# A change to a kernel

A Trainium2 kernel in Tile for eight cores. Each change is traced through the code before it is run; then its result is given, and at the end why.

## The inputs

From the reference program:

~~~python
D_MODEL = 1024
BATCH = 1
SEQ = 1024
DEPTH = 2
N_META = 16
NORM_EPS = 1e-6
SSM_D_INNER = 2 * D_MODEL
SSM_HEAD_DIM = 64
SSM_HEADS = SSM_D_INNER // SSM_HEAD_DIM
SSM_GROUPS = 4
SSM_HEADS_PER_GROUP = SSM_HEADS // SSM_GROUPS
SSM_STATE = 128
SSM_CONV = 4
SSM_CHUNK = 256
SSM_CONV_DIM = SSM_D_INNER + 2 * SSM_GROUPS * SSM_STATE
SSM_IN_DIM = SSM_D_INNER + SSM_CONV_DIM + SSM_HEADS
SB_HEAD_DIM = 64
SB_HEADS = D_MODEL // SB_HEAD_DIM
SB_WIDTH = SB_HEADS * SB_HEAD_DIM
SB_Q_BLOCK = 128
D_FF = 256 * ((8 * D_MODEL // 3 + 255) // 256)
FFN_CONV = 3
kernel_name = 'hybrid_ssd_stickbreaking_yoco'
_drawn_inputs = setup_float32
def setup_float32(seed: int = 0) -> dict:
    key = jax.random.key(0)
    ks = jax.random.split(key, 32)
    n_a = DEPTH // 2
    n_b = DEPTH - n_a
    f32 = jnp.float32
    def nrm(k, shape, scale):
        return jax.random.normal(k, shape, f32) * scale
    def gain(k, shape):
        return 1.0 + 0.02 * jax.random.normal(k, shape, f32)
    dt0 = jnp.exp(jax.random.uniform(ks[6], (n_a, SSM_HEADS), f32, np.log(1e-3), np.log(1e-1)))
    dt_bias = dt0 + jnp.log(-jnp.expm1(-dt0))
    return {
        'x': jax.random.normal(ks[0], (BATCH, SEQ, D_MODEL), f32),
        'meta_tokens': nrm(ks[1], (N_META, D_MODEL), 1.0),
        'ssd_norm': gain(ks[2], (n_a, D_MODEL)),
        'ssd_w_in': nrm(ks[3], (n_a, D_MODEL, SSM_IN_DIM), D_MODEL ** -0.5),
        'ssd_conv_w': nrm(ks[4], (n_a, SSM_CONV, SSM_CONV_DIM), SSM_CONV ** -0.5),
        'ssd_conv_b': nrm(ks[5], (n_a, SSM_CONV_DIM), 0.02),
        'ssd_dt_bias': dt_bias,
        'ssd_a_log': jnp.log(jax.random.uniform(ks[7], (n_a, SSM_HEADS), f32, 1.0, 16.0)),
        'ssd_d_skip': jax.random.uniform(ks[8], (n_a, SSM_HEADS), f32, 0.5, 1.5),
        'ssd_gate_norm': gain(ks[9], (n_a, SSM_D_INNER)),
        'ssd_w_out': nrm(ks[10], (n_a, SSM_D_INNER, D_MODEL), SSM_D_INNER ** -0.5),
        'kv_norm': gain(ks[11], (D_MODEL,)),
        'w_kv': nrm(ks[12], (D_MODEL, 2 * SB_WIDTH), D_MODEL ** -0.5),
        'sb_norm': gain(ks[13], (n_b, D_MODEL)),
        'sb_w_q': nrm(ks[14], (n_b, D_MODEL, SB_WIDTH), D_MODEL ** -0.5),
        'sb_w_o': nrm(ks[15], (n_b, SB_WIDTH, D_MODEL), SB_WIDTH ** -0.5),
        'ffn_norm': gain(ks[16], (DEPTH, D_MODEL)),
        'ffn_w_up': nrm(ks[17], (DEPTH, D_MODEL, 2 * D_FF), D_MODEL ** -0.5),
        'ffn_conv_w': nrm(ks[18], (DEPTH, FFN_CONV, 2 * D_FF), FFN_CONV ** -0.5),
        'ffn_conv_b': nrm(ks[19], (DEPTH, 2 * D_FF), 0.02),
        'ffn_w_down': nrm(ks[20], (DEPTH, D_FF, D_MODEL), D_FF ** -0.5),
        'final_norm': gain(ks[21], (D_MODEL,)),
    }
def setup_float32(seed=0):
    import zlib
    import numpy as np
    out = dict(_drawn_inputs(seed))
    spreads = {}
    factors = {'ssd_gate_norm': 3.409,
     'kv_norm': 6.223,
     'sb_norm': 8.0,
     'ffn_norm': 3.678,
     'ffn_conv_b': 3.706,
     'final_norm': 2.754}
    for name, (base, spread) in spreads.items():
        noise = np.random.default_rng([zlib.crc32(name.encode()), seed]).standard_normal(out[name].shape)
        drawn = base * np.exp(spread * noise) if base else spread * noise
        out[name] = jnp.asarray(drawn.astype(out[name].dtype))
    for name, factor in factors.items():
        out[name] = (out[name] * factor).astype(out[name].dtype)
    return out
def setup_inputs():
    return {k: jnp.asarray(v).astype(jnp.bfloat16) for k, v in setup_float32(0).items()}
~~~

## The kernel

This version passes the check below. Parts that the changes do not touch are left out, as marked.

~~~python
import concourse.bass as bass
from concourse import mybir
BF = mybir.dt.bfloat16
HF = mybir.dt.float16
F32 = mybir.dt.float32
I32 = mybir.dt.int32
A = mybir.AluOpType
F = mybir.ActivationFunctionType
AX = mybir.AxisListType
G8 = [list(range(8))]
# ... lines 11 to 19 stand in the diff
        "sb_w_q": (None, None, ALL),
        "sb_w_o": (None, None, ALL),
        "ffn_w_down": (None, None, ALL),
        "ffn_norm": (None, ALL),
        "final_norm": (ALL,),
    }
class Ev:
    def __init__(self, n=1):
        self.n, self.t = n, 0.0
# ... lines 29 to 31 left out
class Drv:
    LAT = 0.15
    def __init__(self, tokens):
        self.eng = {"PE": 0.0, "ACT": 0.0, "DVE": 0.0, "POOL": 0.0}
# ... lines 36 to 39 left out
        self.cur = None
    def add(self, gen, w=0.0, t=None):
        if t is None:
            t = self.cur.t if self.cur else 0.0
        self.tasks.append(Task(gen, w, t))
    def fire(self, ev, t=None):
        ev.n -= 1
        ev.t = max(ev.t, self.cur.t if t is None else t)
    def rel(self, name):
        self.tok[name].append(self.cur.t)
        self.tok[name].sort()
    def step(self, k):
        self.cur = k
# ... lines 53 to 58 left out
    def run(self):
# ... lines 60 to 63 left out
        while self.tasks:
# ... lines 65 to 102 left out
            _, k, start = best
# ... lines 104 to 111 left out
def op(e, c, tab=None, nd=False):
    return (e, c, tab, nd)
def acq(n, m=1):
    return ("acq", n, m)
def kernel(tc, ins, outs):
    nc = tc.nc
    out = outs[0]
    V, S, P, TE = nc.vector, nc.scalar, nc.gpsimd, nc.tensor
    from contextlib import ExitStack
    with ExitStack() as es:
        wp = es.enter_context(tc.sbuf_pool(name="wp", bufs=1, side="left"))
        kp = es.enter_context(tc.sbuf_pool(name="kp", bufs=2, side="left"))
        sp1c = tc.sbuf_pool(name="sp1", bufs=2, side="left")
        sp2c = tc.sbuf_pool(name="sp2", bufs=2, side="right")
        pools = {"sp1": sp1c.__enter__(), "sp2": sp2c.__enter__()}
        sp = pools["sp1"]
        pp = es.enter_context(tc.psum_pool(name="pp", bufs=1))
        def ps_mm():
            return pp.tile([128, 512], F32, name="ps_mm", tag="mm", bufs=4)
# ... lines 131 to 147 left out
        cw, cb = ins["ssd_conv_w"][0], ins["ssd_conv_b"]
# ... lines 149 to 159 left out
        S.dma_start(out=win[:, :, 256:512], in_=wi[:, :, bass.ds(pid_act * 256 + 2048, 256)])
        S.dma_start(out=win[:, :, 512:640], in_=wi[:, :, bass.ds((pid_act // 2) * 128 + 4096, 128)])
        S.dma_start(out=win[:, :, 640:768], in_=wi[:, :, bass.ds((pid_act // 2) * 128 + 4608, 128)])
# ... lines 163 to 170 left out
        S.dma_start(out=win[:, :, 768:772], in_=wi[:, :, bass.ds(pid_act * 4 + 5120, 4)])
        S.dma_start(out=win[:, :, 0:256], in_=wi[:, :, bass.ds(pid_act * 256, 256)])
# ... lines 173 to 204 left out
        def load_up(l, src):
            wu = wp.tile([128, 8, 704], BF, name=f"wup{l}", tag="wup", bufs=1)
            wup.append(wu)
            us = ins["ffn_w_up"][l].rearrange("(k p) n -> p k n", p=128)
# ... lines 209 to 222 left out
        tri = wp.tile([128, 128], F32, name="tri")
        P.affine_select(out=tri[:], in_=idf[:], compare_op=A.is_ge, fill=0.0, base=0, pattern=[[1, 128]], channel_multiplier=-1)
        P.affine_select(out=idf[:], in_=tri[:], compare_op=A.is_ge, fill=0.0, base=0, pattern=[[-1, 128]], channel_multiplier=1)
        idb = wp.tile([128, 128], BF, name="idb")
        V.tensor_copy(idb[:], idf[:])
        idh = wp.tile([128, 128], HF, name="idh")
        V.tensor_copy(idh[:], idf[:])
        onesf = wp.tile([128, 128], F32, name="onesf")
        V.memset(onesf[:], 1.0)
        mhalf = wp.tile([128, 4], F32, name="mhalf")
# ... lines 233 to 238 stand in the diff
        V.tensor_add(sel[:], sel[:], idf[:, 72:108])
        prmT = [wp.tile([128, 128], F32, name=f"prmT{i}") for i in range(3)]
        def prm_ready(i, n):
            ptb = ps_aux()[:].bitcast(BF)
            TE.transpose(ptb[:, 0:128], prms[i][:], idb[:])
            V.tensor_copy(prmT[i][:, 0:n], ptb[:, 0:n])
        def pc(key, off=0, n=1, w=128):
# ... lines 246 to 252 stand in the diff
        def prm_task(i, n):
            yield acq("aux")
            yield op("PE", 0.1)
            ptb = ps_aux()[:].bitcast(BF)
            TE.transpose(ptb[:, 0:128], prms[i][:], idb[:])
            yield op("DVE", 0.1)
            V.tensor_copy(prmT[i][:, 0:n], ptb[:, 0:n])
            D.rel("aux")
            D.fire(evp[i])
        class Stage:
            def __init__(self, n, stream):
                self.n, self.stream = n, stream
                self.open, self.done = Ev(), Ev(n)
            def enter(self, dsts):
                assert len(dsts) == self.n
                self.cm = tc.collective(replica_groups=G8, shared_outs=dsts, sems=len(dsts), stream=self.stream)
                self.cc = self.cm.__enter__()
                self.i = 0
            def leave(self):
                self.cm.__exit__(None, None, None)
            def send(self, dst, src, pat, us, ev):
                sem = self.cc.sems[self.i]
                self.i += 1
                n = self.cc.remote_dma_broadcast_einops(dst, src, remote_sem=sem, repeat=pat)
                self.cc.wait_inc(sem, n, acquire=[dst])
                t = max(D.cur.t + 0.3, D.dma) + us
                D.dma = t
                D.fire(ev, t + 1.2)
# ... lines 281 to 292 stand in the diff
                if i > 0:
                    yield stg[i - 1].done
# ... lines 295 to 320 stand in the diff
            yield stg[-1].done
            stg[-1].leave()
        def sumsq(sq_tiles, chunks, t0, eps, out):
            n = len(chunks)
            yield acq("aux")
            yield op("PE", 0.1 * n)
            ps = ps_aux()
            for i, c in enumerate(chunks):
                q0, q = CH[c]
                for j, sq in enumerate(sq_tiles):
                    TE.matmul(ps[0:q, i:i + 1], sq[:, q0 - t0:q0 - t0 + q], onesh[:], start=(j == 0), stop=(j == len(sq_tiles) - 1))
# ... lines 332 to 339 left out
        def rbroadcast(rcols, chunks):
            ps = ps_aux()
            t0 = CH[chunks[0]][0]
# ... lines 343 to 346 left out
        hT = wp.tile([128, T], F32, name="hT")
# ... lines 348 to 350 left out
        def x_task(c):
# ... lines 352 to 354 left out
            ss = kp.tile([128, 1], F32, name="ss0", tag="ss0")
# ... lines 356 to 364 left out
            xn = sp.tile([128, 1024], HF, name="xn", tag="xn")
# ... lines 366 to 391 left out
        def hT_task():
# ... lines 393 to 403 left out
            for c in range(8):
                TE.transpose(psx[:, c * 128:(c + 1) * 128], xo[:, c + 1, :], idb[:])
            yield op("DVE", 1.2)
            V.tensor_copy(hT[:, 16:T], psx[:, 0:1024])
            D.rel("aux")
            load_wout(uT[0:1, 0, T - 1:T])
        sp2 = pools["sp2"]
        xraw = [sp2.tile([128, T + 3], HF, name=f"xraw{j}", bufs=1) for j in range(4)]
        xc = [sp2.tile([128, T], HF, name=f"xc{j}", bufs=1) for j in range(4)]
        zs = sp2.tile([128, 2, T], HF, name="zs", bufs=1)
        for j in range(4):
# ... lines 415 to 420 stand in the diff
        dcol = wp.tile([128, 2], F32, name="dcol")
        asp = wp.tile([128, 108], BF, name="asp")
        are = wp.tile([128, 36], F32, name="are")
        arow = wp.tile([128, 128], BF, name="arow")
        ev_dt, ev_arow = Ev(), Ev()
        def dt_task():
            yield ev_win["b"]
            yield acq("aux")
# ... lines 429 to 447 left out
            S.activation(dte[:], dte[:], F.Ln, bias=1.0)
            yield op("DVE", 0.4)
            V.tensor_scalar(aneg[:], aneg[:], -1.0, None, A.mult)
            V.scalar_tensor_tensor(dt[:, 1:9, :], dtx[:, 1:9, :], 0.0, dte[:, 1:9, :], A.max, A.add)
            V.scalar_tensor_tensor(dt[0:16, 0, :], dtx[0:16, 0, :], 0.0, dte[0:16, 0, :], A.max, A.add)
            V.tensor_tensor(dta[:], dt[:], aneg[:].unsqueeze(1).to_broadcast([128, 9, 4]), A.mult)
            yield op("PE", 0.3)
            psa = psd[:, 128:256]
            TE.matmul(psa[:, 0:36], tri[:], dta[:].rearrange("p c e -> p (c e)"), start=True, stop=True)
            TE.matmul(psa[:, 36:72], onesf[:], dta[:].rearrange("p c e -> p (c e)"), start=True, stop=True)
            yield op("DVE", 0.7)
# ... lines 459 to 464 stand in the diff
            V.tensor_tensor(asp[:, 72:108], are[:], asp[:, 36:72], A.subtract)
            yield op("ACT", 0.2, "exp")
            S.activation(cd[:].rearrange("p c e -> p (c e)"), psa[:, 36:72], F.Exp)
            S.activation(dend[:], dend[:], F.Exp)
            D.fire(ev_dt)
            yield op("PE", 0.1)
            psr = psd[:, 256:512].bitcast(BF)
            TE.transpose(psr[0:108, 0:128], asp[:], idb[:])
            yield op("DVE", 0.15)
# ... lines 474 to 483 stand in the diff
                yield ev_u[c]
            yield ev_win["c" if j < 2 else "a" if j < 4 else "b"]
            i = j - 2
            if j >= 2:
                yield evp[1]
                yield acq("cv")
            yield acq("mm")
            yield op("PE", mmc(n, 8))
            ps = ps_mm()
            for k in range(8):
                TE.matmul(ps[:, 0:n], win16[:, k, j * 128:(j + 1) * 128], uT[:, k, t0:t0 + n], start=(k == 0), stop=(k == 7))
            D.fire(ev_in)
            if j < 2:
                yield op("ACT", 0.33, "silu")
                S.activation(zs[:, j, t0:t0 + n], ps[:, 0:n], F.Silu)
# ... lines 499 to 527 stand in the diff
            q0, q = CH[c]
            p = piece_of[c]
            tok = slice(q0, q0 + q)
            yield ev_dt
            for i in range(3):
                yield ev_xc[p][i]
            if c >= 3:
                yield ev_bd[c - 3]
            yield acq("aux")
            yield op("PE", 0.2)
            bank = ps_aux()
# ... lines 539 to 574 left out
        def chunk_b(c):
            q0, q = CH[c]
            p = piece_of[c]
            tok = slice(q0, q0 + q)
            yield ev_arow
            yield ev_xc[p][2]
            yield ev_xc[p][3]
            if c > 0:
                yield ev_bd[c - 1] if c == 1 else ev_bd[c - 2]
            yield acq("cb")
            yield acq("aux", 2)
            yield op("PE", 0.4)
            bct, bank = ps_aux(), ps_aux()
            bc = bct[:].rearrange("p (e l) -> p e l", e=4)
            for e in range(4):
                ce = c * 4 + e
# ... lines 591 to 614 stand in the diff
            yield ev_x[c]
            if c > 0:
                yield ev_a[c - 1]
                D.cur.t = max(D.cur.t, D.eng["POOL"] + 0.15)
            yield op("PE", 0.55)
            py = bank[:, 256:512].rearrange("p (j l) -> p j l", j=2)
            for e in range(4):
                o = py[64 * (e % 2):64 * (e % 2) + 64, e // 2, 0:q]
                TE.matmul(o, xdts[c][0:q, e, :], Gm[0:q, e, 0:q], start=True, stop=(c == 0))
                if c > 0:
                    TE.matmul(o, Sh[c - 1][:, e * 64:(e + 1) * 64], Ce[:, e, 0:q], start=False, stop=True)
            for j in range(2):
                yield ev_xc[p][j]
            yield op("DVE", 0.52)
            yv = sp2.tile([128, 2, 128], HF, name="yv", tag="yv")
            for j in range(2):
                V.scalar_tensor_tensor(yv[:, j, 0:q], xc[j][:, tok], dcol[:, j:j + 1], py[:, j, 0:q], A.mult, A.add)
            D.rel("aux")
            D.rel("cb")
            yield ev_z[p]
            yield op("DVE", 0.2)
# ... lines 636 to 643 stand in the diff
            nch = len(chs)
            yield ev_b[p]
            yield stg[0].open
            yield acq("hg")
            sq = sp2.tile([128, 2, 272], HF, name="sqy", tag="sqy")
            yield op("ACT", 0.55)
            S.activation(sq[:, :, 0:n], yz[:, :, t0:t0 + n], F.Square, scale=512.0 ** -0.5)
            ss = kp.tile([128, nch], F32, name="ssg", tag=f"ssg{nch}")
            yield from sumsq([sq[:, 0, :], sq[:, 1, :]], chs, t0, EPS / 2, ss)
            yield op("POOL", 0.1)
# ... lines 654 to 660 left out
            yield op("POOL", 0.7)
            r = kp.tile([128, nch], F32, name="rg", tag=f"rg{nch}")
            P.tensor_tensor(r[:], stt[:, 0, :], mhalf[:, 0:nch], A.pow)
            yield acq("aux")
            yield op("PE", 0.5)
            pr = rbroadcast(r, chs)
            yield op("DVE", 0.8)
            hg = sp2.tile([128, 544], HF, name="hg", tag="hg")[:, 0:2 * n].rearrange("p (j f) -> p j f", j=2)
            for j in range(2):
# ... lines 670 to 679 stand in the diff
            nch = len(chs)
            yield acq("sq")
            sq = kp.tile([128, 272], HF, name="sqh", tag="sqh")
            yield op("ACT", 0.31)
            S.activation(sq[:, 0:n], hT[:, t0:t0 + n], F.Square, scale=1.0 / 32)
            ss = kp.tile([128, nch], F32, name="ssh", tag=f"ssh{nch}")
            yield from sumsq([sq], chs, t0, EPS / 8, ss)
            yield stg[k].open
            yield op("POOL", 0.1)
            e = Ev()
            sg = B[ssn][p]
            stg[k].send(sg, ss[:], "R p f -> S p R f", 0.05, e)
            yield e
            yield op("DVE", 0.1)
            st = kp.tile([128, nch], F32, name="sth", tag=f"sth{nch}")
            V.tensor_reduce(st[:], sg.rearrange("p r c -> p c r"), AX.X, A.add)
            yield op("POOL", 0.75)
            r = kp.tile([128, nch], F32, name="rh", tag=f"rh{nch}")
            P.tensor_tensor(r[:], st[:], mhalf[:, 0:nch], A.pow)
            yield acq("aux")
            yield op("PE", 0.5)
            pr = rbroadcast(r, chs)
            yield op("DVE", 0.41)
            uo = kp.tile([128, 272], HF, name="uo", tag="uo")
            if gain is None:
                V.tensor_tensor(uo[:, 0:n], hT[:, t0:t0 + n], pr[:, 0:n], A.mult)
            else:
# ... lines 707 to 713 stand in the diff
            yield ev_g[p]
            yield acq("mm")
            yield op("PE", mmc(n, 16))
            ps = ps_mm()
            for kt in range(16):
                TE.matmul(ps[:, 0:n], wout[:, kt, :], B["ya"][p][:, kt // 2, kt % 2, :], start=(kt == 0), stop=(kt == 15))
            yield op("DVE", 0.34)
# ... lines 721 to 727 stand in the diff
            yield ev_in
            yield ev_arow
            sp1c.__exit__(None, None, None)
            pools["ap1"] = es.enter_context(tc.sbuf_pool(name="ap1", bufs=2, side="left", reuse_waits="tile"))
            upb.extend(pools["ap1"].tile([128, T + 2], HF, name=f"upb{j}", bufs=1) for j in range(6))
# ... lines 733 to 735 left out
            D.fire(ev_ap1)
        def pool2():
            yield ev_gate
            sp2c.__exit__(None, None, None)
            ap2 = pools["ap2"] = es.enter_context(tc.sbuf_pool(name="ap2", bufs=2, side="right", reuse_waits="tile"))
# ... lines 741 to 745 left out
            D.fire(ev_ap2)
            wq, wo = W["qkv"], W["o"]
            yield ev_upd[0][1]
# ... lines 749 to 752 left out
            nc.sync.dma_start(out=wq[:, :, 0, :], in_=ins["sb_w_q"][0].rearrange("(k p) n -> p k n", p=128))
            kvs = ins["w_kv"].rearrange("(k p) n -> p k n", p=128)
            nc.sync.dma_start(out=wq[:, :, 1, :], in_=kvs[:, :, bass.ds(pid_sp * 128, 128)])
# ... lines 756 to 770 stand in the diff
            j = h * 3 + jj
            ua = B[f"us{l}"][p]
            yield acq("mm")
            yield op("PE", mmc(n, 8))
            ps = ps_mm()
            for k in range(8):
                TE.matmul(ps[0:w_, 0:n], wup[l][:, k, h * 352 + jj * 128:h * 352 + jj * 128 + w_], ua[:, k, :], start=(k == 0), stop=(k == 7))
            D.fire(ev_upd[l][p])
            ap1 = pools["ap1"]
            t = ap1.tile([128, 272], F32, name="fcv", tag="fcv", bufs=6)
# ... lines 781 to 796 left out
        def up_pair(l, p, jj, hidbox, ev):
            t0, n = PIECES[p]
# ... lines 799 to 807 left out
            if not hidbox:
                yield acq("hid")
                if not hidbox:
                    hidbox.append(pools["ap1"].tile([128, 816], HF, name="hid", tag="hid", bufs=2)[:, 0:3 * n].rearrange("p (j f) -> p j f", j=3))
# ... lines 812 to 814 left out
            hid = hidbox[0]
            yield op("ACT", 0.32, "silu")
            sg = pools["ap1"].tile([128, 272], HF, name="fsg", tag="fsg", bufs=3)
            S.activation(sg[0:w_, 0:n], hold[0][0:w_, 0:n], F.Silu)
            yield op("DVE", 0.21)
            V.tensor_tensor(hid[0:w_, jj, :], sg[0:w_, 0:n], hold[1][0:w_, 0:n], A.mult)
            D.rel("fp")
            D.fire(ev)
        def ffn(l, p):
            t0, n = PIECES[p]
            hidbox = []
            e = Ev(3)
            w0 = D.cur.w
# ... lines 828 to 837 stand in the diff
            yield acq("mm")
            ps = ps_mm()
            for R in range(8):
                if R % 2 == 0:
                    yield op("PE", mmc(n, 6), None, R < 6)
                for j in range(3):
                    w_ = 128 if j < 2 else 96
                    TE.matmul(ps[:, 0:n], wdn[l][0:w_, R, j, :], ha[0:w_, R, j, :], start=(R == 0 and j == 0), stop=(R == 7 and j == 2))
            yield op("DVE", 0.34)
            V.tensor_tensor(hT[:, t0:t0 + n], hT[:, t0:t0 + n], ps[:, 0:n], A.add)
            D.rel("mm")
            if l == 0:
# ... lines 850 to 858 stand in the diff
            yield ev_wq
            ua = B["hs"][p]
            yield acq("mm")
            yield op("PE", mmc(n, 8))
            ps = ps_mm()
            for k in range(8):
                TE.matmul(ps[:, 0:n], W["wq16"][:, k, m, :], ua[:, k, :], start=(k == 0), stop=(k == 7))
            if m == 0:
                yield op("ACT", 0.31)
                S.copy(W["qT"][:, t0:t0 + n], ps[:, 0:n])
                D.rel("mm")
                D.fire(ev_q[p])
            else:
                yield op("DVE", 0.35)
# ... lines 873 to 879 stand in the diff
        def v_task(c):
            q0, q = CH[c]
            p = piece_of[c]
            t0, n = PIECES[p]
            yield ev_us["q"][p]
            yield ev_wq
            ua = B["hs"][p]
            yield acq("aux")
            yield op("PE", mmc(128, 8))
            ps = ps_aux()
            for k in range(8):
                TE.matmul(ps[0:q, 0:128], ua[:, k, q0 - t0:q0 - t0 + q], W["wq16"][:, k, 2, :], start=(k == 0), stop=(k == 7))
            yield op("DVE", 0.2)
            V.tensor_copy(W["vt"][0:q, c, :], ps[0:q, 0:128])
            D.rel("aux")
            D.fire(ev_v[c])
        def at_unit(c, hd, po, ev):
            q0, q = CH[c]
            p = piece_of[c]
            L = q0 + q
            ap2 = pools["ap2"]
# ... lines 901 to 907 stand in the diff
                yield op("PE", mmc(sn))
                ps = ps_mm()
                TE.matmul(ps[0:q, 0:sn], qT[hp, q0:q0 + q], kT[hp, s0:s0 + sn], start=True, stop=True)
                yield op("ACT", 0.09 + sn * 0.000833, "sig")
                S.activation(keep[0:q, s0:s0 + sn], ps[0:q, 0:sn], F.Sigmoid, scale=-0.125)
                D.rel("mm")
# ... lines 914 to 926 stand in the diff
                yield op("PE", 0.07 * len(bs))
                ptw = ps_aux()[:].bitcast(HF).rearrange("p (b t) -> p b t", b=8)
                for b in bs:
                    k0, kn = CH[b]
                    TE.transpose(ptw[0:kn, b - b0, 0:q], wt[0:q, k0:k0 + kn], idh[0:q, 0:q])
                yield op("ACT", 0.2 + len(bs) * 0.107)
                if b0 == 0:
                    S.copy(wT[0:16, 0, 0:q], ptw[0:16, 0, 0:q])
                    if len(bs) > 1:
                        S.copy(wT[:, 1:len(bs), 0:q], ptw[:, 1:len(bs), 0:q])
                else:
                    S.copy(wT[:, b0:b0 + len(bs), 0:q], ptw[:, 0:len(bs), 0:q])
                D.rel("aux")
            yield op("PE", 0.07 * (c + 1))
            for b in range(c + 1):
                k0, kn = CH[b]
                TE.matmul(po[hp, 0:q], vt[0:kn, b, hp], wT[0:kn, b, 0:q], start=(b == 0), stop=(b == c))
# ... lines 944 to 950 stand in the diff
            t0, n = PIECES[p]
            for i in range(p + 1):
                yield ev_k[i]
            yield ev_q[p]
            for b in range(c + 1):
                yield ev_v[b]
            if c == PCH[p][0]:
                yield acq("ot")
                ots[p] = pools["ap2"].tile([128, 272], HF, name="ot", tag="ot")
# ... lines 960 to 965 left out
            D.fire(ev_at[c])
            if c == PCH[p][0]:
                D.fire(ev_ot0[p])
            po = ps_aux()
            e = Ev(2)
            for hd in range(2):
                D.add(at_unit(c, hd, po, e), D.cur.w + 0.1 * hd)
            yield e
            yield op("ACT", 0.2)
            S.copy(ots[p][:, q0 - t0:q0 - t0 + q], po[:, 0:q])
# ... lines 976 to 989 stand in the diff
            yield op("PE", mmc(n, 8))
            ps = ps_mm()
            for k in range(8):
                TE.matmul(ps[:, 0:n], W["o"][:, k, :], B["oa"][p][:, k, :], start=(k == 0), stop=(k == 7))
# ... lines 994 to 1042 stand in the diff
                    yield op("DVE", 0.5)
                    V.tensor_scalar(fo[:, i, :], fsrc, r[:, i:i + 1], None, A.mult)
                nc.sync.dma_start(out=out[0, o0 + 128 * i:o0 + 128 * i + 128, :], in_=fo[:, i, :])
            D.rel("fo")
        def late():
            yield ev_u[8]
            late_params()
            load_up(0, uT[0:1, 0, T - 1:T])
            load_down(0, uT[0:1, 0, T - 1:T])
# ... lines 1052 to 1054 left out
        D.add(prm_task(1, 24), -1.0, 9.0)
        tx = [2.5, 3.5, 3.6, 4.6, 4.7, 9.0, 9.1, 10.0, 10.1]
        for c in range(9):
            D.add(x_task(c), 0.05 * c, tx[c])
# ... lines 1059 to 1088 stand in the diff
~~~

## The check

Each version is built for the chip and then run in the instruction-level simulator with its race detector on. The run must end, and the outputs must be finite and agree with the reference within bounds. A version can fail by a data race, a semaphore race, a deadlock, NaN or inf, wrong values, a read of memory that it has not written, or a refusal by the build. The simulator fills memory that was never written with NaN and refuses most reads of bytes that still belong to an earlier tile. Tile gives a tile its slot at its first write; tiles of one tag take their slots in the order in which the code first writes them, while other ready work may be reordered; a deadlock over slots is found when the kernel is built. The race detector takes semaphore waits and drains, with what follows from them, as order. Queue order serves between TensorE's matmuls and transposes, except in the row-tile case below; on another engine it does not order a compute instruction's write after an earlier compute instruction's read, whatever the distance. It also counts as data races, when nothing orders them, two engines on one PSUM bank and 32-partition quadrant, reads included; two matmuls from different row tiles of one tiling mode into one bank and quadrant; and two Pool instructions in which different Q7 cores both read or both write the same 16 partitions, the cores being counted from each operand's start partition. A wait on an engine's compute instruction covers its earlier compute instructions. Most reads of SBUF or PSUM bytes last written under another tensor's name are refused, padding included.

## Change 1, to the kernel above

~~~diff
--- before.py
+++ after.py
@@ -11,9 +11,11 @@
 ALL = ("core_a", "core_b", "hbm")
 T = 1040
 EPS = 1e-6
-PIECES = [(0, 272), (272, 256), (528, 256), (784, 256)]
+PIECES = [(0, 272), (272, 256), (528, 256), (784, 128), (912, 128)]
+NP = len(PIECES)
+LP = NP - 1
 CH = [(0, 16)] + [(16 + 128 * i, 128) for i in range(8)]
-PCH = [[0, 1, 2], [3, 4], [5, 6], [7, 8]]
+PCH = [[0, 1, 2], [3, 4], [5, 6], [7], [8]]
 def input_shard_spec():
     return {
         "ssd_w_out": (None, None, ALL),
@@ -233,6 +235,8 @@
         V.memset(mhalf[:], -0.5)
         onesh = wp.tile([128, 1], HF, name="onesh")
         V.memset(onesh[:], 1.0)
+        mneg = wp.tile([128, 128], BF, name="mneg")
+        V.tensor_scalar(mneg[:], tri[:], 1.0, 1e30, A.subtract, A.mult)
         sel = wp.tile([128, 36], BF, name="sel")
         V.tensor_copy(sel[:], idf[:, 0:36])
         V.tensor_add(sel[:], sel[:], idf[:, 36:72])
@@ -246,7 +250,7 @@
             ti, r0 = rows[key]
             return prmT[ti][0:w, r0 + off:r0 + off + n]
         es.enter_context(tc.manual_schedule(engines={mybir.EngineType.PE, mybir.EngineType.Activation, mybir.EngineType.DVE, mybir.EngineType.Pool}))
-        D = Drv({"mm": 4, "aux": 4, "xn": 2, "cv": 3, "ca": 2, "cb": 2, "hg": 2, "sq": 2, "uo": 2, "fp": 3, "hid": 2, "at": 2, "po": 2, "ot": 2, "fo": 2, "fh": 2})
+        D = Drv({"mm": 4, "aux": 4, "xn": 2, "cv": 2, "ca": 2, "cb": 2, "hg": 2, "sq": 2, "uo": 2, "fp": 3, "hid": 2, "at": 3, "po": 2, "ot": 2, "fo": 2, "fh": 2})
         evp = [Ev() for _ in range(3)]
         def mmc(n, k=1):
             return k * (n * 0.00052 + 0.002)
@@ -281,12 +285,28 @@
                 D.fire(self.done)
         def ssbuf(name, fs):
             return [wp.tile([128, 8 * f], F32, name=f"{name}{p}")[:].rearrange("p (r f) -> p r f", r=8) for p, f in enumerate(fs)]
-        NCH = [len(PCH[p]) for p in range(4)]
-        def bigs(j, name):
-            return [wp.tile([128, 6528], HF, name=name, tag="big", bufs=4)[:, 0:8 * j * PIECES[p][1]].rearrange("p (r j f) -> p r j f", r=8, j=j) for p in range(4)]
+        NCH = [len(PCH[p]) for p in range(NP)]
+        us_of = lambda us, n: us * n / 256.0
+        def halves(alloc, size, j):
+            def view(p):
+                n = PIECES[p][1]
+                if p < 3 or "t" not in box:
+                    box["t"] = alloc()
+                o = 0 if p < 4 else size // 2
+                if p < 3:
+                    t = box.pop("t")
+                else:
+                    t = box["t"]
+                return t[:, o:o + 8 * j * n]
+            box = {}
+            return view
+        def bigs(j, name, ps):
+            v = halves(lambda: wp.tile([128, 6528], HF, name=name, tag="big", bufs=4), 6528, j)
+            return [v(p).rearrange("p (r j f) -> p r j f", r=8, j=j) for p in ps]
         def uas(name):
-            return [wp.tile([128, 2176], HF, name=name, tag="ua", bufs=4)[:, 0:8 * PIECES[p][1]].rearrange("p (r f) -> p r f", r=8) for p in range(4)]
-        stg = [Stage(16, "a"), Stage(4, "b"), Stage(8, "a"), Stage(12, "b"), Stage(4, "a"), Stage(8, "b")]
+            v = halves(lambda: wp.tile([128, 2176], HF, name=name, tag="ua", bufs=4), 2176, 1)
+            return [v(p).rearrange("p (r f) -> p r f", r=8) for p in range(NP)]
+        stg = [Stage(5 * 2 + 4 * 2, "a"), Stage(5, "b"), Stage(12, "a"), Stage(13, "b"), Stage(5, "a"), Stage(12, "b")]
         B = {}
         def stages():
             for i, st in enumerate(stg):
@@ -295,26 +315,34 @@
                     stg[i - 1].leave()
                 if i == 0:
                     yield ev_u[8]
-                    B["sg1"], B["ya"] = ssbuf("sga", NCH), bigs(2, "ya")
+                    B["sg1"], B["ya"] = ssbuf("sga", NCH), bigs(2, "ya", range(NP))
                     B["sg2"], B["us0"] = ssbuf("sgb", NCH), uas("us")
-                    dsts = B["sg1"] + B["ya"] + B["sg2"] + B["us0"]
+                    dsts = B["sg1"] + B["ya"] + B["sg2"][:LP] + B["us0"][:LP]
                 elif i == 1:
                     yield ev_ap1
-                    dsts = B["ha0"] = bigs(3, "ha")
+                    B["ha0"] = bigs(3, "ha", range(3))
+                    dsts = B["ha0"] + B["sg2"][LP:] + B["us0"][LP:]
                 elif i == 2:
+                    for p in range(NP):
+                        yield ev_upd[0][p]
+                    B["ha0"] = B["ha0"] + bigs(3, "ha", range(3, NP))
                     B["sg3"], B["hs"] = ssbuf("sgc", NCH), uas("hs")
-                    dsts = B["sg3"] + B["hs"]
+                    dsts = B["ha0"][3:] + B["sg3"] + B["hs"]
                 elif i == 3:
-                    B["oa"] = [t[:, :, 0, :] for t in bigs(1, "oa")]
+                    B["oa"] = [t[:, :, 0, :] for t in bigs(1, "oa", range(NP))]
                     B["sg4"] = ssbuf("sgd", NCH)
-                    B["us1"] = [pools["ap2"].tile([128, 8, PIECES[p][1]], HF, name=f"u1_{p}", bufs=1)[:] for p in range(4)]
-                    dsts = B["oa"] + B["sg4"] + B["us1"]
+                    B["us1"] = [pools["ap2"].tile([128, 8, PIECES[p][1]], HF, name=f"u1_{p}", bufs=1)[:] for p in range(NP)]
+                    dsts = B["oa"] + B["sg4"][:LP] + B["us1"][:LP]
                 elif i == 4:
-                    dsts = B["ha1"] = bigs(3, "ha")
+                    B["ha1"] = bigs(3, "ha", range(3))
+                    dsts = B["ha1"] + B["sg4"][LP:] + B["us1"][LP:]
                 else:
-                    B["fa"] = [wp.tile([128, 2176], HF, name="fa", tag="ua", bufs=4)[:, 0:2048].rearrange("p (a r f) -> p a r f", a=2, r=8) for _ in range(4)]
-                    B["sg5"] = ssbuf("sge", [2] * 4)
-                    dsts = B["fa"] + B["sg5"]
+                    B["ha1"] = B["ha1"] + bigs(3, "ha", range(3, NP))
+                    nf = [len([c for c in PCH[p] if c > 0]) for p in range(NP)]
+                    v = halves(lambda: wp.tile([128, 2176], HF, name="fa", tag="ua", bufs=4), 2176, 1)
+                    B["fa"] = [v(p)[:, 0:1024 * nf[p]].rearrange("p (a r f) -> p a r f", a=nf[p], r=8) for p in range(NP)]
+                    B["sg5"] = ssbuf("sge", nf)
+                    dsts = B["ha1"][3:] + B["fa"] + B["sg5"]
                 yield op("POOL", 0.1)
                 st.enter(dsts)
                 D.fire(st.open, D.cur.t + 0.6)
@@ -415,6 +443,7 @@
             V.memset(xraw[j][:, 0:3], 0.0)
         yz = zs
         dt, dtx, dte, dta, acs, cd, dend = [wp.tile([128, 9, 4], F32, name=nm) for nm in ("dt", "dtx", "dte", "dta", "acs", "cd", "dend")]
+        nacs = wp.tile([128, 9, 4], F32, name="nacs")
         V.memset(dt[:], 0.0)
         V.memset(dtx[:], 0.0)
         aneg = wp.tile([128, 4], F32, name="aneg")
@@ -459,6 +488,7 @@
             acf = acs[:].rearrange("p c e -> p (c e)")
             V.tensor_copy(acf, psa[:, 0:36])
             V.tensor_tensor(dend[:].rearrange("p c e -> p (c e)"), psa[:, 36:72], acf, A.subtract)
+            V.tensor_scalar(nacs[:].rearrange("p c e -> p (c e)"), acf, -1.0, None, A.mult)
             V.tensor_copy(asp[:, 0:36], acf)
             V.tensor_tensor(are[:], acf, asp[:, 0:36], A.subtract)
             V.tensor_copy(asp[:, 36:72], are[:])
@@ -474,10 +504,10 @@
             V.tensor_copy(arow[0:108, :], psr[0:108, 0:128])
             D.rel("aux")
             D.fire(ev_arow)
-        ev_raw = [[Ev() for _ in range(4)] for _ in range(4)]
-        ev_xc = [[Ev() for _ in range(4)] for _ in range(4)]
-        ev_z = [Ev(2) for _ in range(4)]
-        ev_in = Ev(24)
+        ev_raw = [[Ev() for _ in range(4)] for _ in range(NP)]
+        ev_xc = [[Ev() for _ in range(4)] for _ in range(NP)]
+        ev_z = [Ev(2) for _ in range(NP)]
+        ev_in = Ev(6 * NP)
         def in_task(p, j):
             t0, n = PIECES[p]
             for c in PCH[p]:
@@ -499,29 +529,38 @@
                 D.rel("mm")
                 D.fire(ev_z[p])
                 return
-            yield op("ACT", 0.29)
+            yield op("ACT", 0.07 + n * 0.00083)
             S.copy(xraw[i][:, 3 + t0:3 + t0 + n], ps[:, 0:n])
+            D.rel("mm")
             D.fire(ev_raw[p][i])
-            t = sp2.tile([128, 272], F32, name="cvt", tag="cvt", bufs=3)
-            w = lambda k: pc(f"cw{i}", k)
-            yield op("ACT", 0.33)
-            S.activation(t[:, 0:n], ps[:, 0:n], F.Identity, bias=pc(f"cb{i}"), scale=w(3))
-            D.rel("mm")
             if p > 0:
                 yield ev_raw[p - 1][i]
-            for k in (2, 1, 0):
-                yield op("DVE", 0.4)
-                V.scalar_tensor_tensor(t[:, 0:n], xraw[i][:, k + t0:k + t0 + n], w(k), t[:, 0:n], A.mult, A.add)
-            yield op("ACT", 0.32, "silu")
-            S.activation(xc[i][:, t0:t0 + n], t[:, 0:n], F.Silu)
+            yield ev_cd[i]
+            yield acq("mm")
+            yield op("PE", mmc(n, 4))
+            ps = ps_mm()
+            for k in range(4):
+                TE.matmul(ps[:, 0:n], cdg[:, i, k, :], xraw[i][:, k + t0:k + t0 + n], start=(k == 0), stop=(k == 3))
+            yield op("ACT", 0.12 + n * 0.00083, "silu")
+            S.activation(xc[i][:, t0:t0 + n], ps[:, 0:n], F.Silu, bias=pc(f"cb{i}"))
+            D.rel("mm")
             D.rel("cv")
             D.fire(ev_xc[p][i])
+        cdg = sp.tile([128, 4, 4, 128], BF, name="cdg", bufs=1)
+        ev_cd = [Ev() for _ in range(4)]
+        def cd_task():
+            yield evp[1]
+            for i in range(4):
+                for k in range(4):
+                    yield op("DVE", 0.1)
+                    V.tensor_scalar(cdg[:, i, k, :], idb[:], pc(f"cw{i}", k), None, A.mult)
+                D.fire(ev_cd[i])
         Sf = wp.tile([128, 256], F32, name="Sf")
         Sh, xdts = {}, {}
-        piece_of = {c: p for p in range(4) for c in PCH[p]}
+        piece_of = {c: p for p in range(NP) for c in PCH[p]}
         ev_a = {c: Ev() for c in range(-1, 9)}
         ev_x = {c: Ev() for c in range(9)}
-        ev_b = [Ev(len(PCH[p])) for p in range(4)]
+        ev_b = [Ev(len(PCH[p])) for p in range(NP)]
         ev_a[-1].n = 0
         ev_bd = {c: Ev() for c in range(9)}
         def chunk_a(c):
@@ -591,24 +630,23 @@
                 TE.matmul(bc[:, e, 0:q], sel[0:108, ce:ce + 1].to_broadcast([108, 128]), arow[0:108, 0:q], start=True, stop=True)
             TE.matmul(bank[0:q, 0:q], xc[2][:, tok], xc[3][:, tok], start=True, stop=True)
             if c > 0:
-                yield op("ACT", 0.5, "exp", True)
+                yield op("ACT", 0.5, "exp")
                 Ec = sp2.tile([128, 4, 128], HF, name="Ec", tag="Ec")
                 S.activation(Ec[:, :, 0:q], bc[:, :, 0:q], F.Exp)
                 yield op("POOL", 1.15, None, True)
                 Ce = sp2.tile([128, 4, 128], HF, name="Ce", tag="Ce")
                 P.tensor_tensor(Ce[:, :, 0:q], Ec[:, :, 0:q], xc[3][:, tok].unsqueeze(1).to_broadcast([128, 4, q]), A.mult)
-            yield op("DVE", 1.0)
-            dd = sp2.tile([128, 4, 128], F32, name="dd", tag="dd")
+            yield op("PE", 0.3)
             for e in range(4):
-                V.tensor_scalar(dd[0:q, e, 0:q], bc[0:q, e, 0:q], acs[0:q, c, e:e + 1], 0.0, A.subtract, A.min)
-            D.rel("aux")
+                TE.matmul(bc[0:q, e, 0:q], idb[0:q, 0:q], mneg[0:q, 0:q], start=False, stop=True, skip_group_check=True)
             M = sp2.tile([128, 4, 128], HF, name="M", tag="M")
-            yield op("ACT", 0.52, "exp", True)
-            S.activation(M[0:q, :, 0:q], dd[0:q, :, 0:q], F.Exp)
-            yield op("DVE", 0.2)
+            yield op("DVE", 0.2, None, True)
             cbm = sp2.tile([128, 128], HF, name="cbm", tag="cbm")
-            V.tensor_tensor(cbm[0:q, 0:q], bank[0:q, 0:q], tri[0:q, 0:q], A.mult)
-            D.cur.t = max(D.cur.t, D.eng["ACT"] + 0.15)
+            V.tensor_copy(cbm[0:q, 0:q], bank[0:q, 0:q])
+            yield op("ACT", 0.8, "exp")
+            for e in range(4):
+                S.activation(M[0:q, e, 0:q], bc[0:q, e, 0:q], F.Exp, bias=nacs[0:q, c, e:e + 1])
+            D.rel("aux")
             yield op("DVE", 0.35)
             Gm = sp2.tile([128, 4, 128], HF, name="Gm", tag="Gm")
             V.tensor_tensor(Gm[0:q, :, 0:q], M[0:q, :, 0:q], cbm[0:q, 0:q].unsqueeze(1).to_broadcast([q, 4, q]), A.mult)
@@ -636,8 +674,8 @@
             V.tensor_tensor(yz[:, :, tok], yv[:, :, 0:q], zs[:, :, tok], A.mult)
             D.fire(ev_bd[c])
             D.fire(ev_b[p])
-        ev_g = [Ev() for _ in range(4)]
-        ev_gate = Ev(4)
+        ev_g = [Ev() for _ in range(NP)]
+        ev_gate = Ev(NP)
         def gate(p):
             t0, n = PIECES[p]
             chs = PCH[p]
@@ -670,10 +708,10 @@
                 V.scalar_tensor_tensor(hg[:, j, :], yz[:, j, t0:t0 + n], pc(f"gate{j}"), pr[:, 0:n], A.mult, A.mult)
             D.rel("aux")
             yield op("POOL", 0.1)
-            stg[0].send(B["ya"][p], hg, "R p j f -> S p R j f", 2.9, ev_g[p])
+            stg[0].send(B["ya"][p], hg, "R p j f -> S p R j f", us_of(2.9, n), ev_g[p])
             D.rel("hg")
             D.fire(ev_gate)
-        ev_us = {k: [Ev() for _ in range(4)] for k in (0, 1, "q")}
+        ev_us = {k: [Ev() for _ in range(NP)] for k in (0, 1, "q")}
         def send_h(p, gain, k, ssn, un, ev):
             t0, n = PIECES[p]
             chs = PCH[p]
@@ -707,7 +745,7 @@
                 V.scalar_tensor_tensor(uo[:, 0:n], hT[:, t0:t0 + n], gain, pr[:, 0:n], A.mult, A.mult)
             D.rel("aux")
             yield op("POOL", 0.1)
-            stg[k].send(B[un][p], uo[:, 0:n], "R p f -> S p R f", 1.5, ev)
+            stg[k].send(B[un][p], uo[:, 0:n], "R p f -> S p R f", us_of(1.5, n), ev)
             D.rel("sq")
         def w_out(p):
             t0, n = PIECES[p]
@@ -721,7 +759,7 @@
             V.tensor_tensor(hT[:, t0:t0 + n], hT[:, t0:t0 + n], ps[:, 0:n], A.add)
             D.rel("mm")
             yield evp[2]
-            yield from send_h(p, pc("gffn", 0), 0, "sg2", "us0", ev_us[0][p])
+            yield from send_h(p, pc("gffn", 0), 0 if p < LP else 1, "sg2", "us0", ev_us[0][p])
         ev_ap1, ev_ap2, ev_wq = Ev(), Ev(), Ev()
         upb, W = [], {}
         def pool1():
@@ -756,15 +794,15 @@
             nc.sync.dma_start(out=wq[:, :, 2, :], in_=kvs[:, :, bass.ds(pid_sp * 128 + 1024, 128)])
             nc.sync.dma_start(out=wo[:], in_=ins["sb_w_o"][0].rearrange("(k p) n -> p k n", p=128))
             wq16 = W["wq16"] = wq[:].bitcast(HF)
-            yield ev_upd[0][3]
+            yield ev_upd[0][LP]
             for k in range(8):
                 yield op("DVE", 0.3)
                 V.tensor_scalar(wq16[:, k, 0, :], wq[:, k, 0, :], pc("gq", k), None, A.mult)
                 V.tensor_scalar(wq16[:, k, 1:3, :], wq[:, k, 1:3, :], pc("gkv", k), None, A.mult)
             D.fire(ev_wq)
-        ev_up = [[[Ev() for _ in range(6)] for _ in range(4)] for _ in range(2)]
-        ev_upd = [[Ev(6) for _ in range(4)] for _ in range(2)]
-        ev_ha = [[Ev() for _ in range(4)] for _ in range(2)]
+        ev_up = [[[Ev() for _ in range(6)] for _ in range(NP)] for _ in range(2)]
+        ev_upd = [[Ev(6) for _ in range(NP)] for _ in range(2)]
+        ev_ha = [[Ev() for _ in range(NP)] for _ in range(2)]
         def up_half(l, p, jj, h, hold, ev):
             t0, n = PIECES[p]
             w_ = 128 if jj < 2 else 96
@@ -828,10 +866,10 @@
             for jj in range(3):
                 D.add(up_pair(l, p, jj, hidbox, e), w0 + 0.2 * jj)
             yield e
-            k = 1 if l == 0 else 4
+            k = (1 if l == 0 else 4) + (0 if p < 3 else 1)
             yield stg[k].open
             yield op("POOL", 0.1)
-            stg[k].send(B[f"ha{l}"][p], hidbox[0], "R p j f -> S p R j f", 4.4, ev_ha[l][p])
+            stg[k].send(B[f"ha{l}"][p], hidbox[0], "R p j f -> S p R j f", us_of(4.4, n), ev_ha[l][p])
             D.rel("hid")
             yield ev_ha[l][p]
             ha = B[f"ha{l}"][p]
@@ -850,9 +888,9 @@
                 yield from send_h(p, None, 2, "sg3", "hs", ev_us["q"][p])
             else:
                 yield from final(p)
-        ev_q, ev_k = [Ev() for _ in range(4)], [Ev() for _ in range(4)]
+        ev_q, ev_k = [Ev() for _ in range(NP)], [Ev() for _ in range(NP)]
         ev_v = [Ev() for _ in range(9)]
-        ev_oa = [Ev() for _ in range(4)]
+        ev_oa = [Ev() for _ in range(NP)]
         def qk_task(p, m):
             t0, n = PIECES[p]
             yield ev_us["q"][p]
@@ -873,7 +911,7 @@
                 V.tensor_copy(W["kT"][:, t0:t0 + n], ps[:, 0:n])
                 D.rel("mm")
                 D.fire(ev_k[p])
-                if p == 3:
+                if p == LP:
                     yield op("DVE", 0.1)
                     load_up(1, W["kT"][0:1, T - 1:T])
                     load_down(1, W["kT"][0:1, T - 1:T])
@@ -901,7 +939,7 @@
             qT, kT, vt = W["qT"], W["kT"], W["vt"]
             hp = slice(64 * hd, 64 * hd + 64)
             yield acq("at")
-            keep = ap2.tile([128, T], F32, name="keep", tag="keep")
+            keep = ap2.tile([128, T + 1], F32, name="keep", tag="keep", bufs=3)
             for s0 in range(0, L, 512):
                 sn = min(512, L - s0)
                 yield acq("mm")
@@ -914,13 +952,13 @@
             yield op("POOL", 0.25)
             P.affine_select(out=keep[0:q, q0:L], in_=keep[0:q, q0:L], compare_op=A.is_gt, fill=1.0, base=0, pattern=[[-1, q]], channel_multiplier=1)
             yield op("DVE", 0.1 + L * 0.0021)
-            pr = ap2.tile([128, T + 1], F32, name="prd", tag="prd")
-            V.memset(pr[0:q, L:L + 1], 1.0)
-            V.tensor_tensor_scan(pr[0:q, 0:L][:, ::-1], keep[0:q, 0:L][:, ::-1], keep[0:q, 0:L], 1.0, A.mult, A.bypass)
-            wt = ap2.tile([128, T], HF, name="wt", tag="wt")
+            V.memset(keep[0:q, L:L + 1], 1.0)
+            V.tensor_tensor_scan(keep[0:q, 0:L][:, ::-1], keep[0:q, 0:L][:, ::-1], keep[0:q, 0:L], 1.0, A.mult, A.bypass)
+            pr = keep
+            wt = ap2.tile([128, T], HF, name="wt", tag="wt", bufs=3)
             yield op("POOL", 0.1 + L * 0.002)
             P.tensor_tensor(wt[0:q, 0:L], pr[0:q, 1:L + 1], pr[0:q, 0:L], A.subtract)
-            wT = ap2.tile([128, 9, 128], HF, name="wT", tag="wT")
+            wT = ap2.tile([128, 9, 128], HF, name="wT", tag="wT", bufs=3)
             for b0 in range(0, c + 1, 8):
                 bs = list(range(b0, min(c + 1, b0 + 8)))
                 yield acq("aux")
@@ -944,7 +982,7 @@
             D.rel("at")
             D.fire(ev)
         ots = {}
-        ev_ot = [Ev(len(PCH[p])) for p in range(4)]
+        ev_ot = [Ev(len(PCH[p])) for p in range(NP)]
         def at_chunk(c):
             q0, q = CH[c]
             p = piece_of[c]
@@ -976,14 +1014,14 @@
             D.rel("aux")
             D.rel("po")
             D.fire(ev_ot[p])
-        ev_ot0 = [Ev() for _ in range(4)]
+        ev_ot0 = [Ev() for _ in range(NP)]
         ev_at = [Ev() for _ in range(9)]
         def w_o(p):
             t0, n = PIECES[p]
             yield ev_ot[p]
             yield stg[3].open
             yield op("POOL", 0.1)
-            stg[3].send(B["oa"][p], ots[p][:, 0:n], "R p f -> S p R f", 1.5, ev_oa[p])
+            stg[3].send(B["oa"][p], ots[p][:, 0:n], "R p f -> S p R f", us_of(1.5, n), ev_oa[p])
             D.rel("ot")
             yield ev_oa[p]
             yield acq("mm")
@@ -994,49 +1032,51 @@
             yield op("DVE", 0.34)
             V.tensor_tensor(hT[:, t0:t0 + n], hT[:, t0:t0 + n], ps[:, 0:n], A.add)
             D.rel("mm")
-            yield from send_h(p, pc("gffn", 1), 3, "sg4", "us1", ev_us[1][p])
+            yield from send_h(p, pc("gffn", 1), 3 if p < LP else 4, "sg4", "us1", ev_us[1][p])
         def final(p):
             chs = [c for c in PCH[p] if c > 0]
+            nf = len(chs)
+            m = 128 * nf
             f0 = CH[chs[0]][0]
             yield acq("fh")
-            yield op("DVE", 0.25, None, True)
+            yield op("DVE", 0.05 + m * 0.0008, None, True)
             fh = kp.tile([128, 256], HF, name="fh", tag="fh")
-            V.tensor_scalar(fh[:], hT[:, f0:f0 + 256], pc("gfin"), None, A.mult)
+            V.tensor_scalar(fh[:, 0:m], hT[:, f0:f0 + m], pc("gfin"), None, A.mult)
             sq = kp.tile([128, 272], HF, name="sqh", tag="sqh")
-            yield op("ACT", 0.31)
-            S.activation(sq[:, 0:256], hT[:, f0:f0 + 256], F.Square, scale=1.0 / 32)
-            ss = kp.tile([128, 2], F32, name="ssh", tag="ssh2")
+            yield op("ACT", 0.09 + m * 0.00085)
+            S.activation(sq[:, 0:m], hT[:, f0:f0 + m], F.Square, scale=1.0 / 32)
+            ss = kp.tile([128, nf], F32, name="ssh", tag=f"ssh{nf}")
             yield from sumsq([sq], chs, f0, EPS / 8, ss)
             yield stg[5].open
             yield op("POOL", 0.1, None, True)
             e, e2 = Ev(), Ev()
             stg[5].send(B["sg5"][p], ss[:], "R p f -> S p R f", 0.05, e)
             yield acq("aux")
-            yield op("PE", 0.14)
+            yield op("PE", 0.07 * nf)
             pf = ps_aux()[:].bitcast(HF)
-            for i in range(2):
+            for i in range(nf):
                 TE.transpose(pf[:, i * 128:(i + 1) * 128], fh[:, i * 128:(i + 1) * 128], idh[:])
-            yield op("DVE", 0.3)
-            ft = kp.tile([128, 2, 128], HF, name="ft", tag="ft")
-            V.tensor_copy(ft[:], pf[:, 0:256].rearrange("p (a f) -> p a f", a=2))
+            yield op("DVE", 0.1 + 0.1 * nf)
+            ft = kp.tile([128, 256], HF, name="ft", tag="ft")
+            V.tensor_copy(ft[:, 0:m], pf[:, 0:m])
             D.rel("aux")
             yield op("POOL", 0.1)
-            stg[5].send(B["fa"][p], ft[:], "R p a f -> S p a R f", 1.5, e2)
+            stg[5].send(B["fa"][p], ft[:, 0:m].rearrange("p (a f) -> p a f", a=nf), "R p a f -> S p a R f", us_of(1.5, m), e2)
             D.rel("fh")
             yield e
             yield op("DVE", 0.1)
-            st = kp.tile([128, 2], F32, name="stf", tag="stf")
+            st = kp.tile([128, nf], F32, name="stf", tag=f"stf{nf}")
             V.tensor_reduce(st[:], B["sg5"][p].rearrange("p r c -> p c r"), AX.X, A.add)
-            yield op("POOL", 0.66)
-            r = kp.tile([128, 2], F32, name="rf", tag="rf")
-            P.tensor_tensor(r[:], st[:], mhalf[:, 0:2], A.pow)
+            yield op("POOL", 0.33 * nf)
+            r = kp.tile([128, nf], F32, name="rf", tag=f"rf{nf}")
+            P.tensor_tensor(r[:], st[:], mhalf[:, 0:nf], A.pow)
             yield e2
             yield acq("fo")
-            fo = pools["ap2"].tile([128, T], F32, name="fo", tag="keep")[:, 0:1024].bitcast(BF).rearrange("p (a f) -> p a f", a=2)
+            fo = pools["ap2"].tile([128, T + 1], F32, name="fo", tag="keep", bufs=3)[:, 0:1024].bitcast(BF).rearrange("p (a f) -> p a f", a=2)
             o0 = f0 - 16
-            for i in range(2):
+            for i in range(nf):
                 fsrc = B["fa"][p][:, i].rearrange("p r f -> p (r f)")
-                if i == 0:
+                if nf == 2 and i == 0:
                     yield op("ACT", 0.95, None, True)
                     S.activation(fo[:, i, :], fsrc, F.Copy, scale=r[:, i:i + 1])
                 else:
@@ -1059,30 +1099,31 @@
         for g, t in (("a", 6.5), ("b", 8.5), ("c", 10.5)):
             D.add(win_task(g), 0.5, t)
         D.add(hT_task(), 3.0)
+        D.add(cd_task(), 0.3, 10.0)
         D.add(dt_task(), 0.0)
         D.add(late(), 1.0)
         D.add(prm_task(2, 128), 2.0, 30.0)
         D.add(stages(), 0.0)
-        for p in range(4):
+        for p in range(NP):
             for i, j in enumerate((2, 3, 4, 5, 0, 1)):
                 D.add(in_task(p, j), 0.5 + 2.0 * p + 0.02 * i)
         for c in range(9):
             D.add(chunk_a(c), 0.2 + 0.4 * c)
             D.add(chunk_b(c), 0.4 + 0.4 * c)
-        for p in range(4):
+        for p in range(NP):
             D.add(gate(p), 0.2 * p)
             D.add(w_out(p), 0.2 * p)
         D.add(pool1(), 0.0)
         D.add(pool2(), 0.0)
         for l in range(2):
-            for p in range(4):
+            for p in range(NP):
                 D.add(ffn(l, p), (2.0 if l == 0 else 3.0) + 0.5 * p)
-        for p in range(4):
+        for p in range(NP):
             D.add(qk_task(p, 1), 1.0 + 0.5 * p)
             D.add(qk_task(p, 0), 1.05 + 0.5 * p)
         for c in range(9):
             D.add(v_task(c), 1.1 + 0.25 * c)
             D.add(at_chunk(c), 0.5 + 0.25 * c)
-        for p in range(4):
+        for p in range(NP):
             D.add(w_o(p), 0.2 * p)
         D.run()
~~~

### Trace

1. Hunk pass, no judgement.
- Pieces become five (272, 256, 256, 128, 128), with NP=5 and LP=4.
- `mneg` [128,128] BF is added in `wp`, made from `tri`.
- Tokens: "cv" 3→2, "at" 2→3.
- `halves` packs pieces 3 and 4 into one slot of "big" or "ua". Stage counts, dsts and semaphores are redone.
- `nacs` is added.
- The conv moves from DVE to PE through `cdg` (pool sp1), a second "mm" bank and `cd_task`.
- chunk_b masks in PSUM (`bc`, an aux bank), and the exp takes bias `nacs`.
- Gate, send_h, w_out and ffn get new sizes and stage indices.
- at_unit scans in place in `keep`, now T+1 wide with bufs=3. `wt` and `wT` get bufs=3.
- `final` handles nf chunks (2 or 1). The closing loops run over NP.

2. Pieces. The starts are 0, 272, 528, 784, 912, and the last ends at 912+128=1040=T. PCH [7] starts at 16+128*6=784 and [8] at 912. These match.

3. Is `mneg` sound by itself? `(tri-1)*1e30` gives 0 for column ≥ row and -1e30 elsewhere, and BF holds that magnitude. `tri` is written by Pool before it. Rows are the key token and columns the query token, so the kept half is right.

4. Stage counts.
- Stage 0: 5 sg1 + 5 ya + 4 sg2 + 4 us0 = 18, declared 10+8.
- Stage 1: 3 ha + 1 + 1 = 5.
- Stage 2: 2 + 5 + 5 = 12.
- Stage 3: 5 + 4 + 4 = 13.
- Stage 4: 3 + 1 + 1 = 5.
- Stage 5: 2 + 5 + 5 = 12.
Senders agree: `0 if p < LP else 1`, `3 if p < LP else 4`, and `(1 if l == 0 else 4) + (0 if p < 3 else 1)`. `self.cc.sems[self.i]` never exceeds its count.

5. `halves`, by hand for bigs j=3.
- p=0: box is empty, so it allocates and pops; the view is 0:6528.
- p=2: the view is 0:6144.
- p=3: allocates and keeps; the view is 0:3072.
- p=4: "t" is in the box and o=3264; the view is 3264:6336, within 6528.
The call with `range(3, NP)` makes a fresh box and starts at 3, which works. For ua, p=4 covers 1088:2112 of 2176. fa with nf [2,2,2,1,1] needs 2048 or 1024 columns and fits.

6. Does a cycle arise between stages? Stage 2 enters after stage 1 is done and after `ev_upd[0][p]` for all p. That event fires after the up matmuls and needs no send of stage 2. Pieces 3 and 4 hold both "hid" tokens until stage 2 opens. Pieces 0..2 released theirs in stage 1, if they took them first, as their lower weights favour. No cycle appears. The driver's choice lines are left out.

7. Conv by PE. xc[l] = sum over k of w_k * xraw[k+t0+l], using diagonal `cdg[:, i, k, :]`. xraw carries three leading zeros, and `ev_raw[p - 1][i]` orders the earlier piece. The Silu bias matches the former Identity bias. The output is at most 272 fp32, inside one bank. BF stationary with HF moving are both 2-byte; the Trainium skill does not say whether mixing them is refused.

8. Lifetime of `cdg`. It stands in `sp`, which is sp1. pool1 waits `ev_in` and `ev_arow`, then runs `sp1c.__exit__`. In in_task, `D.fire(ev_in)` comes right after the projection matmuls, before the conv matmuls that read `cdg`. Can the 30th fire come before a conv? With "cv" at 2, j=4 and j=5 of piece 4 can queue while j=0 and j=1, which need no cv, proceed. The last fire is then from j=5, whose conv is still to be traced. pool1 has weight 0 and no engine op before the exit. Nothing printed holds sp1 open until the last conv, so a use of `cdg` after its pool closed is possible. The driver's choice decides it.

9. chunk_b, written bits. `bct` is one aux tile [128,512] F32, a whole 2 KiB bank, and e owns columns 128e to 128e+127. The first loop issues four matmuls with `start=True, stop=True`. By the Trainium skill's PSUM page, each such start clears the bits of the entire bank over the quadrants written, leaves the data, then sets its own columns.
- After e=0: columns 0..127 set.
- After e=1: only 128..255 set.
- After e=3: only 384..511 set; e=0,1,2 hold data with clear bits.
The matmul `TE.matmul(bank[0:q, 0:q], ...)` goes to the other bank and changes nothing here.

10. Added matmuls: `TE.matmul(bc[0:q, e, 0:q], idb[0:q, 0:q], mneg[0:q, 0:q], start=False, stop=True, skip_group_check=True)`. For e=0 the bits are clear, so the write overwrites: bc becomes mneg and the acs broadcast is lost. The same holds for e=1 and e=2. For e=3 the bits are set and it adds as meant. `skip_group_check=True` silences a check and moves no bit. Chunk 0 (q=16) behaves alike on its columns. `Ec` was read before the overwrite, so Ce stays right for c>0.

11. What does the exp then give? `S.activation(M..., bc..., F.Exp, bias=nacs)`. The masked half gives exp(-1e30 - acs_s) = 0. The kept half of e=0..2 gives exp(-acs_s) instead of exp(acs_l - acs_s). acs is a running sum of dt times a negative rate. dt0 spans 1e-3..1e-1, the projection adds about unit spread, and rates run from 1 to 16. With dt near 0.03 and rate 8, 128 tokens give -acs near 30, so exp is about 1e13. M is HF with a maximum of 65504, passed at -acs of about 11. Many heads pass that, so M holds inf. The removed `A.min` with 0.0 had bounded this exponent.

12. Spread of it: Gm = M * cbm gives ±inf. The matmul `xdts` × Gm sums infinities of both signs into py, so yv gets inf or NaN. A conversion that clipped would instead leave wrong values.

13. Attention in place. The scan writes position i reversed after reading it. in1 runs forward but its operator is `A.bypass`, so its value does not enter. Column L ≤ 1040 fits T+1, and affine_select covers q0:L only, before the memset. `fo` uses the same T+1 shape on tag keep and slices 0:1024. No fault is found.

14. `final`: for nf=1, `ft[:, 0:128]`, `stf1` and `rf1` agree, and the transpose fills pf columns 0:128 only. `V.tensor_copy(ft[:, 0:m], pf[:, 0:m])` reads those columns only.

15. Weighing. The PSUM overwrite happens in every chunk on every schedule and sends inf through fp16 M. The early close of sp1 is schedule-dependent and ranks second. Finite wrong values are the near alternative if no overflow is reached. The forecast is inf or NaN arising from chunk_b.

Verdict before the run: it produces NaN or inf (chance of passing: 14 in 100).

### Result

The version produced NaN or inf.

~~~text
concourse.bass_interp.WorkerFailure: Worker process crashed during simulation: 1 (exit code 1), 2 (exit code 1), 3 (exit code 1), 4 (exit code 1), 5 (exit code 1), 6 (exit code 1), 7 (exit code 1), 8 (exit code 1)
Worker 1 raised bass_rust.NonfiniteError: dt.float32@ps_aux_1108_set:[[512, 128], [1, 128]]_acted has 66 nonfinite elements, 0.40283203125%
(The other workers' errors are in this exception's `raised`, and on stderr.)
~~~

## Trying a fix

Steps 9 to 11 found it. `ps_aux_1108` is likely `bct`, its 128 by 128 view one head. The 66 elements equal 1+2+...+11, the kept triangle of the last eleven rows, where -acs exceeds fp32 exp's limit of about 88.7. Each head needs its broadcast and mask in one uninterrupted group.

~~~diff
--- before.py
+++ after.py
@@ -639,5 +639,7 @@
             yield op("PE", 0.3)
             for e in range(4):
-                TE.matmul(bc[0:q, e, 0:q], idb[0:q, 0:q], mneg[0:q, 0:q], start=False, stop=True, skip_group_check=True)
+                ce = c * 4 + e
+                TE.matmul(bc[0:q, e, 0:q], sel[0:108, ce:ce + 1].to_broadcast([108, q]), arow[0:108, 0:q], start=True, stop=False)
+                TE.matmul(bc[0:q, e, 0:q], idb[0:q, 0:q], mneg[0:q, 0:q], start=False, stop=True)
             M = sp2.tile([128, 4, 128], HF, name="M", tag="M")
             yield op("DVE", 0.2, None, True)
~~~

Each head's broadcast is rebuilt with a start and its mask is added before the next head's start clears the bits, so every kept exponent is acs_l minus acs_s and every masked one is hugely negative. `Ec` still reads the unmasked values first. Four more matmuls per chunk take no new space. The main remaining risk is a hidden fault, such as the early close of the pool holding `cdg`; the build got past it, which makes a pass more likely than not. Chance of passing: 66 in 100.

The patched version stopped with an error in the simulator.

~~~text
concourse.bass_interp.WorkerFailure: Worker process crashed during simulation: 4 (exit code 1), 5 (exit code 1), 6 (exit code 1)
Worker 4 raised RuntimeError: an output partially overlaps an input of the same instruction, and the engine reads and writes as it goes rather than reading the whole input first, so it would read bytes it has already written. Use disjoint tensors, an exact alias, or a layout whose writes trail its reads.
ant_traceback:   File "test.py", line 546, in test_kernel
_ret = kernel(tc, ins, outs)
File "kernel.py", line 1131, in kernel
D.run()
File "kernel.py", line 112, in run
if not self.step(k):
File "kernel.py", line 56, in step
k.req = next(k.gen)
File "kernel.py", line 958, in at_unit
V.tensor_tensor_scan(keep[0:q, 0:L][:, ::-1], keep[0:q, 0:L][:, ::-1], keep[0:q, 0:L], 1.0, A.mult, A.bypass)
[cut]
~~~

### A second try, on top of the first

The first try's fault is gone: the non-finite error no longer shows, and workers 4, 5 and 6 reach attention, where a fault it hid appears. The message, cut after its first traceback, names line 958, the scan in `at_unit`. Its output and first input are both `keep[0:q, 0:L][:, ::-1]`, an exact alias, but its second input `keep[0:q, 0:L]` walks the same bytes forward. The first write goes to column L-1, which that input reaches only at its last element. `A.bypass` keeps the value out of the result, yet the operand is still read. Change 1 set this off by dropping the separate `prd` output; step 13 looked only at the value. A repair must let every input trail the writes: reversing the second input makes it an exact alias and keeps the saved tile.

~~~diff
--- before.py
+++ after.py
@@ -956,5 +956,5 @@
             yield op("DVE", 0.1 + L * 0.0021)
             V.memset(keep[0:q, L:L + 1], 1.0)
-            V.tensor_tensor_scan(keep[0:q, 0:L][:, ::-1], keep[0:q, 0:L][:, ::-1], keep[0:q, 0:L], 1.0, A.mult, A.bypass)
+            V.tensor_tensor_scan(keep[0:q, 0:L][:, ::-1], keep[0:q, 0:L][:, ::-1], keep[0:q, 0:L][:, ::-1], 1.0, A.mult, A.bypass)
             pr = keep
             wt = ap2.tile([128, T], HF, name="wt", tag="wt", bufs=3)
~~~

With all three operands on one reversed pattern, each element is read at the position about to be written and never after its write, which the message itself allows as an exact alias. The bypassed operand adds nothing to the product, so values stay, and no tile or space changes. What remains is the unseen tail: the packed final pieces, the shared slots and the last stages. Those counts agree by hand, so a pass is likelier than a third fault. Chance of passing: 80 in 100.

The patched version passed the check.

The pass confirms that the check meets neither fault; the patched version was not run on a chip. The first edit cures the lost sums at the cost of four repeated matmuls per chunk, the first loop's being redundant for chunk 0. The second edit changes no value, because `A.bypass` drops the operand that it reverses: it only satisfies the simulator's overlap rule. "Each head needs" its own group is too strong: one start for the bank serves too. "let every input trail the writes" is reversed: writes must trail reads, or tensors be disjoint. Only worker 4's error is printed, so "workers 4, 5 and 6 reach attention" is a guess.

## Why change 1 failed

The rule that decides the first fault comes from the Trainium skill's PSUM page: a start clears the written bits of the whole bank in the quadrants it touches and leaves the data outside its own output as it was. The same four starts stood in the passing kernel. Nothing accumulated onto them there, and `A.min` with 0.0 bounded the exponent.

The second fault has its own rule. Where an output overlaps an input of the same instruction, an element must be read before it is overwritten. For a scan, an exact alias ensures this, and a reversed output over a forward input does not. That `A.bypass` drops the value did not excuse the operand in the simulator. In the passing kernel the scan wrote the separate tile `pr`.

The skill page reports the bit rule as measured on trn2 silicon, so a chip would lose the sums too and compute wrong values; not run.

The trace in hindsight. The forecast was right, by the right cause. Steps 9 and 10 decided it. Step 11 supplied the exponent. It expected the overflow at the HF limit in `M`, while the message reports it already in an fp32 value.

Step 13 asked only whether the forward operand's value enters the result and found no fault. The first try's run refused that operand for its overlap, so the change held a second fault, which the non-finite error had hidden.

Step 8 left open whether `cdg` outlives its pool. The patched version keeps those lines, so the check did not meet that fault. It also keeps the new stages and the mixed operands of step 7, which the build accepted. Steps 6 and 8 leaned on the left-out driver, and step 11 on an estimated decay.

To carry over. When a change adds a `start=False` matmul onto columns of a PSUM bank that several `start=True` matmuls filled, replay the written bits of the whole bank after each start. Where the change also drops a clamp before an exp, recompute the exponent that the surviving term leaves. Where it moves an instruction in place, compare the direction of every input with the output's, a bypassed one included.
